# A change to a kernel

A Trainium2 kernel in raw Bass. Each change is traced through the code before it is run; then its result is given, and at the end why.

## The inputs

From the reference program:

~~~python
D_MODEL = 1024
BATCH = 1
SEQ = 512
DEPTH = 1
GRID_W = 64
CTX_LEN = 256
FF_HALF = 2816
F_GROUPS = 4
F_GROUP_DIM = 128
F_WIDTH = F_GROUPS * F_GROUP_DIM
M_HEADS = 4
M_HEAD_DIM = 256
M_WIDTH = M_HEADS * M_HEAD_DIM
CONV_K = 3
CHUNK = 128
N_ADA = 9
EPS = 1e-6
COL_F = 0
COL_Q = COL_F + F_WIDTH
COL_K = COL_Q + M_WIDTH
COL_V = COL_K + M_WIDTH
COL_O = COL_V + M_WIDTH
COL_GATES = COL_O + M_WIDTH
COL_BR = COL_GATES + 4 * M_HEADS
IN_WIDTH = COL_BR + 2 * D_MODEL
DN_HEADS = 8
DN_HEAD_DIM = 128
DN_DIM = DN_HEADS * DN_HEAD_DIM
DN_CHUNK = 64
CONV_WIDTH = 4
SGU_GROUPS = 8
SGU_GROUP_DIM = 128
SGU_DIM = SGU_GROUPS * SGU_GROUP_DIM
SGU_CHUNK = 128
N_GROUPS = 4
EXPERTS_PER_GROUP = 4
N_EXPERTS = N_GROUPS * EXPERTS_PER_GROUP
TOP_K_IN_GROUP = 2
EXPERT_FF = 256
DEEPNORM_ALPHA = (2.0 * DEPTH) ** 0.25
DEEPNORM_BETA = (8.0 * DEPTH) ** -0.25
LN_EPS = 1e-5
NORM_EPS = 1e-6
PROJ_SIZES = (3 * DN_DIM, DN_DIM, DN_HEADS, DN_HEADS, 2 * SGU_DIM, D_MODEL, D_MODEL)
def setup_inputs(seed=0):
    out = dict(first_inputs(seed))
    for name, value in second_inputs(seed + 1).items():
        if name != "x":
            out[name + "_2"] = value
    return out
def setup_inputs(seed=0):
    import zlib
    import numpy as np
    out = dict(_drawn_inputs(seed))
    spreads = {}
    factors = {'conv_b': 36.957,
     'head_g': 2.782,
     'sgu_ln_g_2': 5.486,
     'sgu_ln_b_2': 30.532,
     'router_group_b_2': 6.702,
     'router_expert_b_2': 29.398,
     'ln2_b_2': 2.851,
     'dn_norm_g_2': 2.803,
     'spatial_b_2': 2.76}
    for name, (base, spread) in spreads.items():
        noise = np.random.default_rng([zlib.crc32(name.encode()), seed]).standard_normal(out[name].shape)
        drawn = base * np.exp(spread * noise) if base else spread * noise
        out[name] = __import__('jax').numpy.asarray(drawn.astype(out[name].dtype))
    for name, factor in factors.items():
        out[name] = (out[name] * factor).astype(out[name].dtype)
    return out
~~~

## The kernel

This version passes the check below. Parts that the changes do not touch are left out, as marked.

~~~python
import contextlib
import numpy as np
import concourse.bass as bass
from concourse import mybir
F32 = mybir.dt.float32
F32R = mybir.dt.float32r
ALU = mybir.AluOpType
ACT = mybir.ActivationFunctionType
ds = bass.ds
P = 128
D = 1024
KT = D // P
T = 512
TC = 256
W = T + TC
# ... lines 16 to 19 left out
DH = 256
# ... lines 21 to 32 left out
RING_RAW, RING_W = 6, 6
ALPHA = 2.0 ** 0.25
# ... lines 35 to 40 left out
TMP = CONST + 4608
MAIN = TMP + 5 * W * 4 + 1024
# ... lines 43 to 47 left out
PARAM_AT = {}
_at = 0
for _n, _s in PARAM_SIZES:
    PARAM_AT[_n] = _at
# ... lines 52 to 59 left out
START = {}
# ... lines 61 to 67 left out
class Stage:
    def __init__(self, e, name):
        self.e, self.nc, self.name, self.used = e, e.nc, name, []
    def sem(self, name):
        s = self.nc.alloc_semaphore(f"{self.name}_{name}")
        self.used.append(s)
        return s
    def sb(self, name, shape, offset, dt=F32):
        size = int(np.prod(shape[1:])) * 4
        assert offset + size <= LIMIT, (self.name, name, offset + size - LIMIT)
        return self.nc.alloc_sbuf_tensor_at(f"{self.name}_{name}", shape, dt, offset=offset)
# ... lines 79 to 154 left out
def pe_feature_major(e, p, kt, ntile, xh, xl, ctx, between=None, ready=None, half=None):
    done = None
    order = [(n, k) for k in range(kt) for n in range(ntile)] if ready is not None else \
# ... lines 158 to 175 left out
def pe_token_major(e, p, ncol, xh, xl, ctx):
    done = None
    for t in range(NCH + (NCC if ctx else 0)):
        bank = e.bank[2 * p + t // 2] if t < NCH else e.bank[4 + p]
        out = bank[:, (t % 2) * ncol:(t % 2 + 1) * ncol]
        for k in range(KT):
            col = slice(k * ncol, (k + 1) * ncol)
            tok = slice(t * P, (t + 1) * P)
# ... lines 184 to 187 left out
def parts_of(w):
    return [(slice(0, T), 0)] + ([(slice(T, W), 1)] if w == W else [])
NSTRIP = 4
SLOT = 2 * P
EARLY = 9
PER_STEP = 3
class Conditioning:
    def __init__(self, e):
        self.e, self.st = e, Stage(e, "cond")
        self.SC = self.st.sb("sc", [P, KT, 32], MAIN + 141312)
        self.PS = self.st.sb("ps", [P, 2], MAIN + 142336)
        self.ring = [self.st.sb(f"ring{r}", [P, KT * SLOT], MAIN + r * 8192) for r in range(PER_STEP)]
        self.part = [self.st.sb(f"part{r}", [P, SLOT], TMP + 4 * W * 4 + r * SLOT * 4) for r in range(4)]
        self.landed = [self.st.sem(f"landed{r}") for r in range(PER_STEP)]
        self.used, self.parted, self.turned, self.mixed, self.chain = (
            self.st.sem(n) for n in ("used", "parted", "turned", "mixed", "chain"))
        self.steps = (ADA * D // SLOT - EARLY) // PER_STEP
        assert EARLY + PER_STEP * self.steps == ADA * D // SLOT
    def product(self, out, w):
        for k in range(KT):
            q = 32 * (k % NSTRIP)
            last = self.e.nc.tensor.matmul(out[q:q + 32, :], self.SC[:, k, :], w[:, k * SLOT:(k + 1) * SLOT],
                                           start=k < NSTRIP, stop=k >= KT - NSTRIP)
        return last
    def turn(self, out, part):
        for t in range(2):
            last = self.e.nc.tensor.matmul(out[:, 2 * t:2 * t + 2], part[:, t * P:(t + 1) * P], self.PS[:, :],
                                           start=True, stop=True)
        return last
    def shift(self, n0, n, src):
        at = PARAM_AT["b_ada"] + 2 * n0
        return self.e.nc.vector.tensor_tensor(
            self.e.mods[:, 2 * n0:2 * (n0 + n), :], src.rearrange("p (m s) -> p m s", s=2),
            self.e.params[:, at:at + 2 * n].unsqueeze(2).to_broadcast([P, 2 * n, 2]), ALU.add)
    def gains(self, before, after):
        e, V = self.e, self.e.nc.vector
        for s in range(2):
            for j in before:
                at, g = (3 * j + 1) * KT, PARAM_AT["norm_g"] + 2 * j * KT
                last = V.scalar_tensor_tensor(e.gs[:, j, :, s], e.mods[:, at:at + KT, s], 1.0, e.params[:, g:g + KT],
                                              ALU.add, ALU.mult)
            for j in after:
                at, g = (3 * j + 2) * KT, PARAM_AT["norm_g"] + (2 * j + 1) * KT
# ... lines 231 to 236 stand in the diff
        for r in range(PER_STEP):
            if i > 1:
                sp.wait_ge(self.used, PER_STEP * (i - 2) + r + 1)
            sp.dma_start(self.ring[r][:, :], self.e.dram["w_ada"][EARLY + PER_STEP * (i - 1) + r]
                         ).then_inc(self.landed[r], 16)
    def pe(self, pe, i):
        if i > 1:
            pe.wait_ge(self.parted, PER_STEP * (i - 1))
            for r in range(PER_STEP):
                n = PER_STEP * (i - 2) + r
                last = self.turn(self.e.bank[7][:, SLOT + 4 * r:SLOT + 4 * r + 4], self.part[n % 4])
            last.then_inc(self.turned, 1)
        if i <= self.steps:
            for r in range(PER_STEP):
                pe.wait_ge(self.landed[r], 16 * i)
                if i > 1 and r == PER_STEP - 1:
                    pe.wait_ge(self.mixed, i - 1)
                self.product(self.out(r), self.ring[r]).then_inc(self.used, 1)
    def act(self, act, i):
        if i <= self.steps:
            for r in range(PER_STEP):
                n = PER_STEP * (i - 1) + r
                act.wait_ge(self.used, PER_STEP * i)
                if n >= 4:
                    act.wait_ge(self.turned, (n - 4) // PER_STEP + 1)
                self.e.nc.scalar.activation(self.part[n % 4][:, :], self.out(r), ACT.Copy).then_inc(self.parted, 1)
    def dve(self, dve, i):
        if i > 1:
            dve.wait_ge(self.turned, i - 1)
            self.shift(EARLY + PER_STEP * (i - 2), PER_STEP, self.e.bank[7][:, SLOT:SLOT + 4 * PER_STEP]
                       ).then_inc(self.mixed, 1)
        if i > self.steps:
            dve.wait_ge(self.mixed, self.steps)
            self.gains((1, 2), (0, 1, 2)).then_inc(self.chain, 1)
class FirstNorm:
    def __init__(self, e, uh, ul):
# ... lines 273 to 292 stand in the diff
        sp.dma_start(e.params[:, :], e.dram["params"]).then_inc(self.params_in, 16)
        sp.dma_start(e.ident[:, :], e.dram["ident"]).then_inc(self.params_in, 16)
        sp.dma_start(e.cond.PS[:, :], e.dram["strip_sel"]).then_inc(self.params_in, 16)
# ... lines 296 to 334 stand in the diff
            nc.scalar.activation(e.whi[p][:, :], e.raw[p][:, :], ACT.Copy).then_inc(e.w_hi, 1)
        act.wait_ge(self.params_in, 48)
        act.wait_ge(self.consts_set, 1)
        for s, n in enumerate(("c", "c_ctx")):
            at = PARAM_AT[n]
            nc.scalar.activation(e.cond.SC[:, :, s], e.params[:, at:at + KT], ACT.Silu).then_inc(self.silu, 1)
        for k in range(KT):
            act.wait_ge(self.x_in[2 * k // KT], 16)
            if k >= 2:
                act.wait_ge(self.summed, k - 1)
            nc.scalar.activation(self.sq[k % 2][:, :], self.x[:, k, :], ACT.Square).then_inc(self.squared, 1)
        act.wait_ge(self.mean_ready, 1)
        for c, s in parts_of(W):
# ... lines 348 to 358 stand in the diff
            for c, s in parts_of(W):
                last = nc.scalar.activation(self.t[k % 4][:, c], self.x[:, k, c], ACT.Identity,
                                            scale=e.gs[:, 0, k, s:s + 1], bias=e.mods[:, k, s:s + 1])
# ... lines 362 to 370 stand in the diff
        def low(p):
            dve.wait_ge(e.w_hi, p + 1)
            V.tensor_tensor(e.wlo[p][:, :], e.raw[p][:, :], e.whi[p][:, :].bitcast(F32), ALU.subtract
                            ).then_inc(e.w_split, 1)
        V.memset(e.one_col[:, :], 1.0)
# ... lines 376 to 378 left out
        V.memset(e.cond.SC[:, :, :], 0.0)
# ... lines 380 to 382 left out
            if k == 0:
                V.tensor_copy(self.acc[:, :], self.sq[0][:, :]).then_inc(self.summed, 1)
            else:
                dve.wait_ge(self.summed, k)
                V.tensor_tensor(self.acc[:, :], self.acc[:, :], self.sq[k % 2][:, :], ALU.add).then_inc(self.summed, 1)
# ... lines 388 to 409 stand in the diff
        if squares:
            self.sq = [st.sb(f"run_sq{r}", [P, w], TMP + r * W * 4) for r in range(2)]
            self.squared = st.sem("run_squared")
        self.acc = st.sb("run_acc", [P, w], TMP + 4 * W * 4)
        self.summed = st.sem("run_summed")
# ... lines 415 to 428 left out
class NormFront:
    def __init__(self, e, name, w, y, uh, ul, seg, acc=None, post=None, pre=None, rstd=None, store=None):
        self.e, self.st, self.w, self.y, self.uh, self.ul = e, Stage(e, name), w, y, uh, ul
        self.acc, self.post, self.pre, self.store, self.rstd = acc, post, pre, store, rstd
        self.after = e.summed if e.block is not None else None
# ... lines 434 to 436 left out
        self.mean_ready, self.std_ready, self.rstd_ready, self.scaled, self.added, self.squared, self.sq_summed, \
            self.normed, self.hi_ready, self.lo_ready, self.kept, self.stored = (self.st.sem(n) for n in (
                "mean_ready", "std_ready", "rstd_ready", "scaled", "added", "squared", "sq_summed", "normed",
                "hi_ready", "lo_ready", "kept", "stored"))
    def r(self, n, s):
        if self.rstd is not None:
            return self.rstd[:, slice(T, W) if s else slice(0, T)]
        bank = self.e.bank[(4, 6)[n] + s]
# ... lines 445 to 457 left out
    def pe(self, pe):
# ... lines 459 to 466 left out
        if self.pre is not None:
            pe.wait_ge(self.std_ready, 1)
# ... lines 469 to 474 left out
    def act(self, act):
        nc, e = self.e.nc, self.e
        def root(n):
            for c, s in parts_of(self.w):
                last = nc.scalar.activation(self.r(n, s), self.r(n, s), ACT.Sqrt, bias=e.eps[:, 0:1])
            last.then_inc(self.std_ready, 1)
# ... lines 481 to 502 left out
    def dve(self, dve):
        nc, e, y = self.e.nc, self.e, self.y
        def scale(k, gain, j, done, n):
            for c, s in parts_of(self.w):
                last = nc.vector.scalar_tensor_tensor(self.t(k, s, n), y[:, k, c], gain[:, j, k, s:s + 1], self.r(n, s),
                                                      ALU.mult, ALU.mult)
            last.then_inc(done, 1)
        def invert(n):
            dve.wait_ge(self.std_ready, n + 1)
# ... lines 512 to 515 left out
        if self.post is not None:
# ... lines 517 to 521 left out
            for k in range(KT):
# ... lines 523 to 528 left out
                dve.wait_ge(self.scaled, k + 1)
# ... lines 530 to 539 left out
        if self.pre is not None:
            scale(0, e.gs, self.pre, self.normed, 1)
            for k in range(KT):
                if k + 1 < KT:
                    if k + 1 >= self.ring:
                        dve.wait_ge(self.lo_ready, k + 2 - self.ring)
                    scale(k + 1, e.gs, self.pre, self.normed, 1)
                dve.wait_ge(self.hi_ready, k + 1)
                for c, s in parts_of(self.w):
                    last = nc.vector.scalar_tensor_tensor(self.ul[:, k, c], self.t(k, s, 1),
                                                          e.mods[:, 3 * self.pre * KT + k, s:s + 1],
# ... lines 551 to 558 left out
def ffn(e, name, up, down, w, htiles, uh, ul, y, hid_at, front=None, late_load=None, cond=None):
    st = Stage(e, name)
# ... lines 561 to 565 left out
    silu_ready, hi_ready, lo_ready, loaded = (st.sem(n) for n in ("silu_ready", "hi_ready", "lo_ready", "loaded"))
# ... lines 567 to 572 left out
    with block_of(e) as block:
        @block.sync
        def _(sp):
            if front is not None:
                front.sp(sp)
            fed = sp_span[0]
            if cond is not None:
                for i in range(1, cond.steps + 1):
                    feed_sp(e, sp, (fed, fed + 1))
                    if i == 1:
                        sp.wait_ge(front.normed, KT)
                    fed += 1
                    cond.sp(sp, i)
# ... lines 586 to 595 left out
        def _(pe):
            if front is not None:
                front.pe(pe)
            for half in range(2):
                def up_slot(nm, i, p, g, ih, gh, ready=None):
                    pe_slot_begin(e, pe, g)
                    pe_feature_major(e, p, KT, 2, uh, ul, ctx, ready=ready).then_inc(e.slot_done, 1)
                g0, g1 = START[f"{up}{half}"]
                if front is not None and half == 0:
# ... lines 605 to 611 stand in the diff
                        slots(pe, g0 + 1, g1, up_slot)
                else:
                    slots(pe, g0, g1, up_slot)
                def down_slot(nm, i, p, g, ih, gh, ready=None):
                    pe_slot_begin(e, pe, g)
                    pe_feature_major(e, p, htiles, 1, hh, hl, ctx, ready=ready).then_inc(e.slot_done, 1)
# ... lines 618 to 621 left out
        def _(act):
            if front is not None:
                front.act(act)
            for half in range(2):
# ... lines 626 to 635 left out
                g0, g1 = START[f"{up}{half}"]
                if cond is not None and half == 0:
                    for g in range(g0, g1):
                        slots(act, g, g + 1, silu_slot)
                        if 1 <= g - g0 <= cond.steps + 1:
                            cond.act(act, g - g0)
                else:
                    slots(act, g0, g1, silu_slot)
            slots(act, *START[f"{down}1"], lambda nm, i, p, g, ih, gh: running.act(act, tile_at(y, i), i, p, g))
        @block.vector
        def _(dve):
            if front is not None:
                front.dve(dve)
                dve.wait_ge(e.slot_done, a + 1)
            if cond is None:
                running.dve_start(dve)
            for half in range(2):
# ... lines 653 to 657 left out
                        last = nc.vector.tensor_tensor(v[p][:, T:W], sil[p][:, T:W], e.bank[4 + p][:, TC:2 * TC],
                                                       ALU.mult)
                    last.then_inc(e.acc_free, 1)
                    dve.wait_ge(hi_ready, n + 1)
                    nc.vector.tensor_tensor(tile_at(hl, i), v[p][:, :], tile_at(hh, i).bitcast(F32), ALU.subtract
                                            ).then_inc(lo_ready, 1)
# ... lines 664 to 669 stand in the diff
                    running.dve_start(dve)
                else:
                    slots(dve, g0, g1, mul_slot)
                def out_slot(nm, i, p, g, ih, gh):
                    dve.wait_ge(e.slot_done, g + 1)
                    yv = tile_at(y, i)
# ... lines 676 to 687 left out
    if front is not None:
        front.st.close()
    if cond is not None:
        cond.st.close()
# ... lines 692 to 753 left out
        for st in r.stages:
            st.close()
def project_1(e, uh, ul, K, Q, V, XF, bias_tok, front, rows):
    st = Stage(e, "proj")
# ... lines 758 to 760 left out
    bias_in, tap_done, silu_done, spilled = (st.sem(n) for n in ("bias_in", "tap_done", "silu_done", "spilled"))
# ... lines 762 to 768 left out
    with block_of(e) as block:
        @block.sync
        def _(sp):
            front.sp(sp)
            sp.wait_ge(front.lo_ready, KT)
# ... lines 774 to 782 left out
        def _(pe):
# ... lines 784 to 794 left out
            slots(pe, *START["gates"], fm(1, True, ready=lambda k: pe.wait_ge(front.lo_ready, k + 1)))
# ... lines 796 to 803 left out
        def _(act):
            g0 = START["gates"][0]
            at = PARAM_AT["bgate"]
            front.act(act)
            act.wait_ge(e.slot_done, g0 + 1)
            act.wait_ge(front.stored, 16)
            nc.scalar.activation(GR[:, 0:T], e.bank[2 * (g0 % 2)][:, :], ACT.Identity, bias=e.params[:, at:at + 1])
            nc.scalar.activation(GR[:, T:W], e.bank[4 + g0 % 2][:, 0:TC], ACT.Identity,
                                 bias=e.params[:, at:at + 1]).then_inc(e.acc_free, 1)
# ... lines 813 to 899 left out
class Fourier:
    def __init__(self, e, XF, yh, yl, at, c_at, uh, ul):
        self.e, self.st, self.XF, self.yh, self.yl, self.uh, self.ul = e, Stage(e, "four"), XF, yh, yl, uh, ul
        sb = self.st.sb
# ... lines 904 to 906 left out
        self.const_in, self.ab_psum, self.ab_ready, self.y_psum, self.y_part, self.hi_ready, self.lo_ready, self.u_in = (
            self.st.sem(n) for n in ("const_in", "ab_psum", "ab_ready", "y_psum", "y_part", "hi_ready", "lo_ready",
                                     "u_in"))
        self.dft_in = [self.st.sem(f"dft_in{s}") for s in range(2)]
# ... lines 911 to 972 left out
class ScanRows:
    def __init__(self, e, GR, LF, B, RM, ZERO, MP, GC, AE):
        self.e, self.st = e, Stage(e, "rows")
        self.GR, self.LF, self.B, self.RM, self.ZERO, self.MP, self.GC, self.AE = GR, LF, B, RM, ZERO, MP, GC, AE
        self.pre_ready, self.abs_ready, self.exp_ready, self.ln_ready, self.rows_ready, self.col_psum, self.col_ready, \
            self.chain = (self.st.sem(n) for n in ("pre_ready", "abs_ready", "exp_ready", "ln_ready", "rows_ready",
# ... lines 979 to 983 left out
    def act_gates(self, act):
# ... lines 985 to 988 left out
        nc.scalar.activation(self.RM[:, :], self.B[:, :], ACT.Exp, scale=-1.0).then_inc(self.exp_ready, 1)
# ... lines 990 to 1035 left out
        for m, (rows, bank, at) in enumerate(((self.LF, 6, 0), (self.B, 6, n * R), (self.GR, 7, 0))):
# ... lines 1037 to 1048 left out
def scan(e, Q, K, V, C, S, HT, RM, LF, GC, AE, DEC, SEL, MASK, tnum_at, four):
    st = Stage(e, "scan")
# ... lines 1051 to 1065 left out
    RD = [st.sb(f"rd{r}", [P, 2, MH], tnum_at + 2 * 4128 + r * 32) for r in range(2)]
    sel_in, zeroed, dec_psum, dec_ready, turned, kept, bc_done, w1_done, wm_done, sw_done, kw_done, num_done, inter_done, aged, upd_done,         c_done, t_done, rd_done, h_first, h_scaled, h_again, chain = (
            st.sem(n) for n in ("sel_in", "zeroed", "dec_psum", "dec_ready", "turned", "kept", "bc_done", "w1_done",
# ... lines 1069 to 1081 left out
    with block_of(e) as block:
# ... lines 1083 to 1094 left out
        def _(pe):
            def turn(n):
                kind, c, m = turns[n]
                cc, out = slice(c * P, (c + 1) * P), e.bank[2 + n % 4]
                if n >= 4:
                    pe.wait_ge(kept, n - 3)
                for t in range(4):
                    if kind == "k":
                        last = nc.tensor.transpose(out[:, t * P:(t + 1) * P], K[:, 4 * m + t, cc], e.ident[:, :])
                    else:
                        for k in range(2):
                            last = nc.tensor.matmul(out[:, t * P:(t + 1) * P], K[:, 2 * t + k, cc], Q[:, 2 * t + k, cc],
                                                    start=k == 0, stop=k == 1)
                last.then_inc(turned, 1)
# ... lines 1109 to 1166 left out
        def _(act):
            def keep(n):
                kind, c, m = turns[n]
                act.wait_ge(turned, n + 1)
                out = S[:, c, :, :] if kind == "s" else K[:, 4 * m:4 * m + 4, c * P:(c + 1) * P]
                nc.scalar.activation(out, e.bank[2 + n % 4][:, :].rearrange("p (m c) -> p m c", c=P), ACT.Copy,
                                     scale=DH ** -0.5).then_inc(kept, 1)
            def weigh(g):
# ... lines 1175 to 1180 left out
                nc.scalar.activation(WM[:, :, :], W1[:, :, :], ACT.Exp, scale=-1.0).then_inc(wm_done, 1)
                if upd[g]:
# ... lines 1183 to 1186 left out
                    for h in range(MH):
                        last = nc.scalar.activation(KW[g % 2][:, h, :].rearrange("p (t c) -> p t c", c=P),
                                                    K[:, 2 * h:2 * h + 2, c:c + P], ACT.Copy,
                                                    scale=WM[:, h, end:end + 1])
# ... lines 1191 to 1202 left out
            def settle(g):
# ... lines 1204 to 1206 left out
                for h in range(MH):
                    last = nc.scalar.activation(HT[:, ch, h * DH:(h + 1) * DH], TN[r][:, h, 0:DH], ACT.Copy,
                                                scale=RD[r][:, 1, h:h + 1])
# ... lines 1210 to 1246 left out
        def _(dve):
# ... lines 1248 to 1252 left out
            def shift(g):
                j, d, c, ch, end = where(g)
                dve.wait_ge(bc_done, g + 1)
                if g:
                    dve.wait_ge(wm_done, g)
                for h in range(MH):
                    at = ch * R + 32 * d + h
                    last = nc.vector.scalar_tensor_tensor(W1[:, h, :], e.bank[g % 2][:, h * P:(h + 1) * P],
                                                          GC[:, at:at + 1], MASK[:, d * P:(d + 1) * P],
                                                          ALU.subtract, ALU.add)
                last.then_inc(w1_done, 1)
# ... lines 1264 to 1320 left out
class TurnGate:
    def __init__(self, e, name, x, heads, rstd, gain, gate, oh, ol, factor=None):
        self.e, self.st, self.heads, self.wide, self.factor = e, Stage(e, name), heads, D // heads, factor
        self.x, self.rstd, self.gain, self.gate, self.oh, self.ol = x, rstd, gain, gate, oh, ol
# ... lines 1325 to 1328 left out
        self.chain, self.ms_ready, self.sd_ready, self.scaled, self.turned, self.v_ready, self.hi_ready, self.lo_ready = (
            self.st.sem(n) for n in ("chain", "ms_ready", "sd_ready", "scaled", "turned", "v_ready", "hi_ready",
                                     "lo_ready"))
    def dve_norm(self, dve):
# ... lines 1333 to 1361 left out
        last.then_inc(self.scaled, 1)
# ... lines 1363 to 1368 left out
    def pe(self, pe, i):
        e = self.e
        pe.wait_ge(self.scaled, 1)
        if i:
            pe.wait_ge(self.v_ready, 2 * i)
        for n in range(2):
# ... lines 1375 to 1377 left out
            last.then_inc(self.turned, 1)
# ... lines 1379 to 1382 left out
    def dve(self, dve, i):
# ... lines 1384 to 1386 left out
        for n in range(2):
            dve.wait_ge(self.turned, 2 * i + n + 1)
# ... lines 1389 to 1400 left out
        return pe_feature_major(e, p, KT, 2, xh, xl, False, between=norm and (lambda: norm.pe(pe, i)), ready=ready)
# ... lines 1402 to 1429 left out
def product_gate_split(e, seg, xh, xl, gate, other, yh, yl, ready=None, pe_last=None, act_last=None):
    st = Stage(e, seg + "_s")
    nc = e.nc
    t_ready, v_ready, hi_ready = (st.sem(n) for n in ("t_ready", "v_ready", "hi_ready"))
# ... lines 1434 to 1460 left out
        return pe_feature_major(e, p, KT, 2, xh, xl, False, ready=ready)
# ... lines 1462 to 1464 left out
def product_out(e, seg, xh, xl, out, res, res_src, res_after, squares, ready):
    st = Stage(e, seg)
    res_in = st.sem("res_in")
# ... lines 1468 to 1495 left out
class DeltaRows:
    def __init__(self, e, GR, R, SEL, COL, GL, at):
        self.e, self.st, self.GR, self.R, self.SEL, self.COL, self.GL = e, Stage(e, "drows"), GR, R, SEL, COL, GL
# ... lines 1499 to 1501 left out
        self.sel_in, self.x_ready, self.abs_ready, self.exp_ready, self.ln_ready, self.beta_ready, self.g_ready, \
            self.kd_pre, self.rows_ready, self.col_psum, self.col_ready, self.gl_ready, self.chain = (
                self.st.sem(n) for n in ("sel_in", "x_ready", "abs_ready", "exp_ready", "ln_ready", "beta_ready",
# ... lines 1505 to 1508 left out
    def act_rows(self, act):
# ... lines 1510 to 1517 left out
        nc.scalar.activation(t2[:, :], t1[:, :], ACT.Exp, scale=-1.0).then_inc(self.exp_ready, 1)
# ... lines 1519 to 1570 left out
def project_delta(e, xh, xl, QF, KF, KT_, VT, GR, RQ, CN, CK, front, rows, at, R, SEL, COL, GL, LMASK, DMASK, areas, reload):
    st = Stage(e, "proj2")
# ... lines 1573 to 1577 left out
    con_done, tap_done, silu_done, spilled, turned, kept, squared, r2_done, rr_done, chain = (
        st.sem(n) for n in ("con_done", "tap_done", "silu_done", "spilled", "turned", "kept", "squared", "r2_done",
                            "rr_done", "chain"))
    a, b = START["gates2"][0], START["wqkv2"][1]
    g0, g1 = START["wqkv2"]
# ... lines 1583 to 1601 left out
    LM0, PB, KD, KBE, S, X1, XT1, QK1, QK2, N1, WT, VN = (
        halves(n, units) for n in ("lm0", "pb", "kd", "kbe", "s", "x1", "xt1", "qk1", "qk2", "n1", "wt", "vn"))
# ... lines 1604 to 1607 left out
    s = {n: sd.sem(n) for n in names}
# ... lines 1609 to 1628 left out
    half_done = st.sem("half_done")
    with block_of(e) as block:
        @block.sync
        def _(sp):
            feed_sp(e, sp, (sp_span[0], sp_span[0] + 1))
            front.sp(sp)
            sp.wait_ge(front.lo_ready, KT)
# ... lines 1636 to 1645 left out
            wait(sp, "scaled", ALL)
            reload(sp)
        @block.gpsimd
        def _(pool):
# ... lines 1650 to 1662 left out
            def scale(c, x):
                wait(pool, "o_psum", 2 * (c - 1) + x + 1)
                wait(pool, "v_psum", 2 * (c - 1) + x + 1)
                hh = slice(4 * x, 4 * x + 4)
                kt, vt = KT_[:, c, hh, :], VT[:, c, hh, :]
                for out, src, col in ((four(KD[x]), kt, COL[:, c, 3, hh]), (four(KBE[x]), kt, CK[:, c, hh]),
                                      (vt, vt, COL[:, c, 1, hh])):
                    last = nc.gpsimd.tensor_tensor(out, src, col.unsqueeze(2).to_broadcast([P, 4, P]), ALU.mult)
                last.then_inc(s["scaled"], 1)
# ... lines 1672 to 1694 left out
        def _(pe):
# ... lines 1696 to 1702 left out
            def turn_slot(i):
                for n in range(2):
                    if n == 0:
                        pe.wait_ge(silu_done, i + 1)
                    else:
                        pe.wait_ge(e.acc_free, g0 + i + 1)
# ... lines 1709 to 1716 left out
                    last.then_inc(turned, 1)
            slots(pe, *START["gates2"], fm(1, ready=lambda k: pe.wait_ge(front.lo_ready, k + 1)))
# ... lines 1719 to 1781 left out
            def turn(c, m, x):
                wait(pe, "p_ready", step(c, m + 1, x) + 1)
                for n in range(4):
                    last = nc.tensor.transpose(head(e.bank[x], n), head(XT[c % 2][x], n), e.ident[:, :])
                last.then_inc(s["t_psum"], 1)
# ... lines 1787 to 1795 left out
            def keys(c, x):
                wait(pe, "xt_ready", step(c, LAST, x) + 1)
                wait(pe, "scaled", 2 * c + x + 1)
# ... lines 1799 to 1878 left out
        def _(act):
# ... lines 1880 to 1882 left out
            def begin(i):
                p = (g0 + i) % 2
                if i:
                    act.wait_ge(e.acc_free, g0 + i)
                for n in range(2):
                    if i == NS - 1 and n == 0:
                        act.wait_ge(half_done, 1)
                    else:
                        act.wait_ge(e.slot_done, g0 + i + 1)
                    nc.scalar.activation(con[n][:, :], e.bank[2 * p + n][:, :], ACT.Copy,
                                         scale=column_of(e, conv_w + 72, i, n)).then_inc(con_done, 1)
            def finish(i):
                for n in range(2):
                    act.wait_ge(tap_done, 6 * i + 3 * n + 3)
                    if i > NQK:
                        act.wait_ge(turned, 2 * i - 1 + n)
                    nc.scalar.activation(target(i, n), con[n][:, :], ACT.Silu
                                         ).then_inc(e.acc_free if n else silu_done, 1)
            def square(i):
                for n in range(2):
                    act.wait_ge(turned, 2 * i + n + 1)
# ... lines 1904 to 1911 left out
            def decay(c, x):
                wait(act, "dec", 2 * c + x + 1)
                nc.scalar.activation(EA[:, :], EA[:, :], ACT.Exp)
                nc.scalar.activation(EB[:, :], EB[:, :], ACT.Exp, scale=-1.0).then_inc(s["dec_exp"], 1)
# ... lines 1916 to 1924 left out
            def turn(c, m, x):
                wait(act, "t_psum", tstep(c, m, x) + 1)
                wait(act, "xy_psum", step(c, m, x) + 1)
                nc.scalar.activation(X[c % 2][x][:, :], e.bank[x][:, :], ACT.Copy).then_inc(s["x_ready"], 1)
# ... lines 1929 to 1936 left out
            def inter(c, x):
                wait(act, "i_psum", 2 * c + x + 1)
                wait(act, "scaled", 2 * c + x + 1)
                for n in range(4):
                    h = 4 * x + n
                    last = nc.scalar.activation(VT[:, c, h, :], head(out_banks[x][0], n), ACT.Copy,
                                                scale=COL[:, c, 2, h:h + 1])
# ... lines 1944 to 1986 left out
        def _(dve):
# ... lines 1988 to 2003 left out
            def keep(i):
                for n in range(2):
                    m = 2 * i + n - DNH
                    dve.wait_ge(turned, 2 * i + n + 1)
# ... lines 2008 to 2114 left out
def sgu_project(e, xh, xl, VT, LNP, UG, space):
    st = Stage(e, "sguv")
# ... lines 2117 to 2121 left out
    ln_in, gelu_done, var_ready, std_ready, chain = (st.sem(n) for n in ("ln_in", "gelu_done", "var_ready", "std_ready",
# ... lines 2123 to 2126 left out
    with block_of(e) as block:
# ... lines 2128 to 2148 left out
        def _(act):
# ... lines 2150 to 2159 left out
            nc.scalar.activation(rs[:, :], mv[:, :, 1], ACT.Sqrt, bias=e.eps[:, 1:2]).then_inc(std_ready, 1)
# ... lines 2161 to 2167 left out
        def _(dve):
# ... lines 2169 to 2182 left out
            dve.wait_ge(std_ready, 1)
# ... lines 2184 to 2192 left out
class Spatial:
    def __init__(self, e, VT, UG, WS, SB, gh, gl):
        self.e, self.st = e, Stage(e, "spat")
# ... lines 2196 to 2200 left out
        self.ws_in, self.w_ready, self.mixed, self.t_ready, self.v_ready, self.hi_ready, self.lo_ready = (
            self.st.sem(n) for n in ("ws_in", "w_ready", "mixed", "t_ready", "v_ready", "hi_ready", "lo_ready"))
# ... lines 2203 to 2250 left out
class OutRows:
    def __init__(self, e, yh, yl, X, XR, LN1, at):
        self.e, self.st, self.yh, self.yl, self.ready = e, Stage(e, "late"), yh, yl, None
        self.X, self.XR, self.LN1 = X, XR, LN1
        self.a, self.b = START["w_out2"]
        sb = self.st.sb
# ... lines 2257 to 2264 left out
        self.flat_ready, self.logits_turned = self.st.sem("flat_ready"), self.st.sem("logits_turned")
        self.res_in, self.rw_in, self.ln_in, self.res_turned, self.res_rows, self.rwh_ready, self.rwl_ready, \
            self.gw_ready, self.const_psum, self.turned, self.hi_ready, self.lo_ready, self.routed, self.mv_ready, \
            self.sd_ready, self.chain, self.half_row, self.row_ready = (self.st.sem(n) for n in (
# ... lines 2269 to 2292 left out
    def act_residual(self, act, n):
        t, half = n // 2, n % 2
        act.wait_ge(self.res_turned, n + 1)
        self.e.nc.scalar.activation(self.X[:, t, half * 512:(half + 1) * 512], self.e.bank[4 + n % 4][:, :], ACT.Copy,
                                    scale=ALPHA).then_inc(self.res_rows, 1)
# ... lines 2298 to 2303 left out
    def pe(self, pe):
        nc, e = self.e.nc, self.e
        def product(p, t, k):
            out = e.bank[2 * p + t // 2][:, (t % 2) * 256:(t % 2 + 1) * 256]
            col, tok = slice(k * 256, (k + 1) * 256), slice(t * P, (t + 1) * P)
            nc.tensor.matmul(out, self.yh[:, k, tok], e.whi[p][:, col], start=k == 0, stop=False)
            nc.tensor.matmul(out, self.yh[:, k, tok], e.wlo[p][:, col], start=False, stop=False)
            return nc.tensor.matmul(out, self.yl[:, k, tok], e.whi[p][:, col], start=False, stop=k == KT - 1)
        def turn(i):
            pe.wait_ge(e.acc_free, self.a + i + 1)
            if i:
                pe.wait_ge(self.lo_ready, 2 * i)
            else:
                pe.wait_ge(self.res_rows, 2 * NCH)
            for n in range(2):
                for t in range(NCH):
                    last = nc.tensor.transpose(e.bank[4 + n][:, t * P:(t + 1) * P],
                                               self.X[:, t, (2 * i + n) * P:(2 * i + n + 1) * P], e.ident[:, :])
                last.then_inc(self.turned, 1)
# ... lines 2323 to 2369 left out
    def act(self, act):
# ... lines 2371 to 2375 left out
        for i in range(self.b - self.a):
            if i:
                act.wait_ge(self.routed, i)
            for n in range(2):
                act.wait_ge(self.turned, 2 * i + n + 1)
# ... lines 2381 to 2456 left out
class Grouping:
    def __init__(self, e, late, tok, dest, gsel):
        self.e, self.st, self.late = e, Stage(e, "route"), late
# ... lines 2460 to 2477 left out
        self.const_in, self.e1_pre, self.e1_ready, self.e2_pre, self.e2_ready, self.mg_ready, self.count_psum, \
            self.dest_ready, self.rec_ready, self.gsel_ready, self.chain = (
                self.st.sem(n) for n in ("const_in", "e1_pre", "e1_ready", "e2_pre", "e2_ready", "mg_ready", "count_psum",
                                         "dest_ready", "rec_ready", "gsel_ready", "chain"))
        self.late_chain = self.st.sem("late_chain")
# ... lines 2483 to 2517 left out
        V = nc.vector
# ... lines 2519 to 2587 left out
        V, done = self.e.nc.vector, [0]
# ... lines 2589 to 2598 left out
def moe(e, lead, late):
    nc = e.nc
    st = Stage(e, "moe")
# ... lines 2602 to 2623 left out
    landed = [st.sem(f"landed{r}") for r in range(RING_RAW)]
    xb_in = [st.sem(f"xb_in{r}") for r in range(2)]
    out_done = [st.sem(f"out_done{r}") for r in range(2)]
    init_done, scattered, lnp_in, hi_done, lo_done, pe_slot, silu_done, gate_done, pe_turn, hh_done, hl_done, \
        x_turn, xh_done, xs_ready, evac_done, stat_done, mv_done, sd_done, rs_done, rows_done, gain_done, y_done = (
            st.sem(n) for n in ("init_done", "scattered", "lnp_in", "hi_done", "lo_done", "pe_slot",
# ... lines 2630 to 2632 left out
    order = []
# ... lines 2634 to 2909 left out
def layout_stream(w, kt, ntile, order=None):
# ... lines 2911 to 2931 left out
def layout_inputs(i):
# ... lines 2933 to 2940 left out
    order = (0, 2, 1, 3)
    dram["gates"] = layout_stream(pad_rows([gt[:, 4 * m:4 * m + 4] for m in order]), KT, 1)
    params = {
# ... lines 2944 to 3041 left out
    e.params, e.mods = resident("params", [P, NPARAM]), resident("mods", [P, ADA * KT, 2])
    e.gs, e.gg = resident("gs", [P, 3, KT, 2]), resident("gg", [P, 3, KT, 2])
    e.ident, e.ones, e.mean_ones = (resident(n, [P, P]) for n in ("ident", "ones", "mean_ones"))
    e.one_col, e.eps = resident("one_col", [P, 1]), resident("eps", [P, 2])
    e.bank = [nc.alloc_psum_tensor(f"bank{b}", [P, 512], F32) for b in range(8)]
# ... lines 3047 to 3050 left out
def program(nc, dram):
# ... lines 3052 to 3054 left out
    n1 = FirstNorm(e, uh, ul)
    y = nc.alloc_sbuf_tensor_at("y_a", [P, KT, W], F32, offset=MAIN)
    xr = nc.alloc_sbuf_tensor_at("xr", [P, KT, W], F32, offset=MAIN + 24576)
    with one_block(e):
        acc = ffn(e, "fa", "gu_a", "dn_a", W, HTILES, uh, ul, y, MAIN + 73728, front=n1, late_load=(xr, dram["x"]),
                  cond=e.cond)
# ... lines 3061 to 3063 left out
        K, V, Q = at("K", [P, KT, W], 74752), at("V", [P, NCH + NCC, D + MH], 99328), at("Q", [P, KT, T], 124032)
# ... lines 3065 to 3073 left out
    S, HT = at("S", [P, NCH, MH, P], 41216), at("HT", [P, NCH, D], 58368)
# ... lines 3075 to 3097 left out
    with one_block(e):
# ... lines 3099 to 3106 left out
        COL, GL = at("COL", [P, NCH, 4, DNH], 125952), at("GL", [P, DNH, NCH], 126464)
# ... lines 3108 to 3163 left out
~~~

## The check

Each version is built for the chip and then run in the instruction-level simulator with its race detector on. The run must end, and the outputs must be finite and agree with the reference within bounds. A version can fail by a data race, a semaphore race, a deadlock, NaN or inf, wrong values, a read of memory that it has not written, or a refusal by the build. The simulator fills memory that was never written with NaN and refuses most reads of bytes that still belong to an earlier tile.

## Change 1, to the kernel above

~~~diff
--- before.py
+++ after.py
@@ -231,6 +231,13 @@
                 last = V.scalar_tensor_tensor(e.gg[:, j, :, s], e.mods[:, at:at + KT, s], 1.0 if j == 1 else 0.5,
                                               e.params[:, g:g + KT], ALU.mult, ALU.mult)
         return last
+    def first_gains(self, j):
+        e, k = self.e, slice(2 * j, 2 * j + 2)
+        for s in range(2):
+            g = PARAM_AT["norm_g"] + 2 * j
+            last = e.nc.vector.scalar_tensor_tensor(e.gs[:, 0, k, s], e.mods[:, KT + 2 * j:KT + 2 * j + 2, s], 1.0,
+                                                    e.params[:, g:g + 2], ALU.add, ALU.mult)
+        return last
     def out(self, r):
         return self.e.bank[6 + r // 2][:, (r % 2) * SLOT:(r % 2 + 1) * SLOT]
     def sp(self, sp, i):
@@ -273,20 +280,26 @@
         self.e, self.uh, self.ul = e, uh, ul
         e.cond = Conditioning(e)
         self.st = st = Stage(e, "n1")
-        self.ada = [st.sb(f"ada{r}", [P, KT * SLOT], MAIN + 24576 + r * 8192) for r in range(EARLY)]
-        self.part = [st.sb(f"part{r}", [P, SLOT], MAIN + 98304 + r * SLOT * 4) for r in range(EARLY)]
+        room = dict(zip([r for j in range(KT // 2) for r in (j, KT // 2 + j)] + [KT],
+                        [73728 + n * 8192 for n in range(7)] + [40960, 131072]))
+        self.ada = [st.sb(f"ada{r}", [P, KT * SLOT], MAIN + room[r]) for r in range(EARLY)]
+        self.part = [st.sb(f"part{r}", [P, SLOT], MAIN + (64512 + r * SLOT * 4 if r < KT else 139264)) for r in range(EARLY)]
         self.x = st.sb("x", [P, KT, W], MAIN)
         self.sq = [st.sb(f"sq{r}", [P, W], TMP + r * W * 4) for r in range(2)]
         self.acc, self.rstd = st.sb("acc", [P, W], TMP + 2 * W * 4), st.sb("rstd", [P, W], TMP + 4 * W * 4)
         self.t = [st.sb(f"t{r}", [P, W], TMP + r * W * 4) for r in range(4)]
         self.landed = [st.sem(f"landed{r}") for r in range(EARLY)]
         self.x_in = [st.sem(f"x_in{h}") for h in range(2)]
+        self.late_set = self.st.sem("late_set")
         (self.params_in, self.used, self.parted, self.turned, self.silu, self.consts_set, self.chain, self.squared,
          self.summed, self.mean_ready, self.std_ready, self.rstd_ready, self.scaled, self.gains_set, self.normed,
          self.hi_ready, self.lo_ready) = (st.sem(n) for n in (
              "params_in", "used", "parted", "turned", "silu", "consts_set", "chain", "squared", "summed", "mean_ready",
              "std_ready", "rstd_ready", "scaled", "gains_set", "normed", "hi_ready", "lo_ready"))
-        self.out = [e.bank[r // 2][:, (r % 2) * SLOT:(r % 2 + 1) * SLOT] for r in range(EARLY)]
+        self.order = [r for j in range(KT // 2) for r in (j, KT // 2 + j)] + [KT]
+        self.places = {r: e.bank[n // 2][:, (n % 2) * SLOT:(n % 2 + 1) * SLOT] for n, r in enumerate(self.order)}
+        self.places[KT] = e.bank[6][:, 0:SLOT]
+        self.out = [self.places[r] for r in range(EARLY)]
         assert EARLY * SLOT == (2 * KT + 2) * P
     def sp(self, sp):
         e = self.e
@@ -296,39 +309,50 @@
         for h in range(2):
             kk = slice(h * KT // 2, (h + 1) * KT // 2)
             sp.dma_start(self.x[:, kk, :], e.dram["x"][:, kk, :]).then_inc(self.x_in[h], 16)
-        for r in range(EARLY):
-            if r == EARLY - 1:
+        for n, r in enumerate(self.order):
+            if n == 4:
                 sp.dma_start(e.raw[0][:, :], e.dram["gu_a0"][0]).then_inc(e.w_landed[0], 16)
             sp.dma_start(self.ada[r][:, :], e.dram["w_ada"][r]).then_inc(self.landed[r], 16)
         sp.dma_start(e.raw[1][:, :], e.dram["gu_a0"][1]).then_inc(e.w_landed[1], 16)
     def pe(self, pe):
         nc, e = self.e.nc, self.e
-        def turn(out, r0, r1):
-            pe.wait_ge(self.parted, r1)
-            for r in range(r0, r1):
-                last = e.cond.turn(out[:, 4 * (r - r0):4 * (r - r0) + 4], self.part[r])
-            return last
+        def turn(j):
+            pe.wait_ge(self.parted, 2 * j + 2)
+            if j == 1:
+                pe.wait_ge(self.std_ready, 1)
+            if j >= 2:
+                pe.wait_ge(self.chain, j - 1)
+            for r in (j, KT // 2 + j):
+                last = e.cond.turn(e.bank[5 + 2 * (j % 2)][:, 4 * r:4 * r + 4], self.part[r])
+            last.then_inc(self.turned, 1)
         pe.wait_ge(self.silu, 2)
         pe.wait_ge(self.params_in, 48)
-        for r in range(EARLY):
+        for n, r in enumerate(self.order[:-1]):
             pe.wait_ge(self.landed[r], 16)
             e.cond.product(self.out[r], self.ada[r]).then_inc(self.used, 1)
-            if r == 0:
+            if n == 0:
                 pe.wait_ge(self.summed, KT)
                 for c, s in parts_of(W):
                     last = nc.tensor.matmul(e.bank[6 + s][:, 0:c.stop - c.start], e.mean_ones[:, :], self.acc[:, c],
                                             start=True, stop=True)
                 last.then_inc(self.mean_ready, 1)
-            if r in (3, 5, 7):
-                turn(e.bank[5][:, 4 * (r - 3):4 * (r - 1)], r - 3, r - 1)
-            if r == 7:
-                turn(e.bank[5][:, 24:32], 6, 8).then_inc(self.turned, 1)
-        turn(e.bank[7][:, 0:4], 8, 9).then_inc(self.turned, 1)
+            if n in (3, 5, 7):
+                turn((n - 3) // 2)
+        turn(3)
+    def pe_late(self, pe, i):
+        e = self.e
+        if i == 0:
+            pe.wait_ge(self.landed[KT], 16)
+            e.cond.product(self.out[KT], self.ada[KT]).then_inc(self.used, 1)
+        else:
+            pe.wait_ge(self.parted, EARLY)
+            e.cond.turn(e.bank[7][:, 32:36], self.part[KT]).then_inc(self.turned, 1)
+            pe.wait_ge(self.late_set, 1)
     def act(self, act):
         nc, e = self.e.nc, self.e
-        def parts(r0, r1):
-            act.wait_ge(self.used, r1)
-            for r in range(r0, r1):
+        def parts(n0, n1):
+            act.wait_ge(self.used, n1)
+            for r in self.order[n0:n1]:
                 nc.scalar.activation(self.part[r][:, :], self.out[r], ACT.Copy).then_inc(self.parted, 1)
         def high(p):
             act.wait_ge(e.w_landed[p], 16)
@@ -348,11 +372,14 @@
             last = nc.scalar.activation(self.acc[:, c], e.bank[6 + s][:, 0:c.stop - c.start], ACT.Sqrt,
                                         bias=e.eps[:, 0:1])
         last.then_inc(self.std_ready, 1)
-        for r in range(0, 8, 2):
-            parts(r, r + 2)
+        parts(0, 2)
         high(0)
-        act.wait_ge(self.gains_set, 1)
+        parts(2, 4)
         for k in range(KT):
+            if k in (2, 4):
+                parts(2 + k, 4 + k)
+            if k % 2 == 0:
+                act.wait_ge(self.gains_set, k // 2 + 1)
             act.wait_ge(self.scaled, k + 1)
             if k >= 4:
                 act.wait_ge(self.lo_ready, k - 3)
@@ -362,9 +389,8 @@
             last.then_inc(self.normed, 1)
             act.wait_ge(self.normed, k + 1)
             nc.scalar.activation(self.uh[:, k, :], self.t[k % 4][:, :], ACT.Copy).then_inc(self.hi_ready, 1)
-            if k == 0:
-                parts(8, 9)
         high(1)
+        parts(8, 9)
     def dve(self, dve):
         nc, e = self.e.nc, self.e
         V = nc.vector
@@ -388,22 +414,32 @@
         dve.wait_ge(self.std_ready, 1)
         V.reciprocal(self.rstd[:, :], self.acc[:, :]).then_inc(self.rstd_ready, 1)
         dve.wait_ge(self.rstd_ready, 1)
+        def scale(k):
+            V.tensor_tensor(self.x[:, k, :], self.x[:, k, :], self.rstd[:, :], ALU.mult).then_inc(self.scaled, 1)
+        def first_mods(j):
+            dve.wait_ge(self.turned, j + 1)
+            for r in (j, KT // 2 + j):
+                last = e.cond.shift(r, 1, e.bank[5 + 2 * (j % 2)][:, 4 * r:4 * r + 4])
+            last.then_inc(self.chain, 1)
+            dve.wait_ge(self.chain, j + 1)
+            e.cond.first_gains(j).then_inc(self.gains_set, 1)
+        scale(0)
+        first_mods(0)
+        scale(1)
+        low(0)
+        scale(2)
         for k in range(KT):
-            V.tensor_tensor(self.x[:, k, :], self.x[:, k, :], self.rstd[:, :], ALU.mult).then_inc(self.scaled, 1)
-        dve.wait_ge(self.turned, 1)
-        e.cond.shift(0, 8, e.bank[5][:, 0:32]).then_inc(self.chain, 1)
-        dve.wait_ge(self.chain, 1)
-        e.cond.gains((0,), ()).then_inc(self.gains_set, 1)
-        low(0)
-        for k in range(KT):
+            if k + 3 < KT:
+                scale(k + 3)
+            if k % 2 == 0 and k < 6:
+                first_mods(k // 2 + 1)
             dve.wait_ge(self.hi_ready, k + 1)
             V.tensor_tensor(self.ul[:, k, :], self.t[k % 4][:, :], self.uh[:, k, :].bitcast(F32), ALU.subtract
                             ).then_inc(self.lo_ready, 1)
-            if k == 2:
-                dve.wait_ge(self.turned, 2)
-                e.cond.shift(8, 1, e.bank[7][:, 0:4]).then_inc(self.chain, 1)
-                dve.wait_ge(self.chain, 2)
         low(1)
+    def dve_late(self, dve):
+        dve.wait_ge(self.turned, 5)
+        self.e.cond.shift(8, 1, self.e.bank[7][:, 32:36]).then_inc(self.late_set, 1)
 class RunningSum:
     def __init__(self, e, st, w, squares):
         self.e, self.squares = e, squares
@@ -605,7 +641,11 @@
                     slots(pe, g0, g0 + 1, lambda *s: up_slot(*s, ready=lambda k: pe.wait_ge(front.lo_ready, k + 1)))
                     if cond is not None:
                         for g in range(g0 + 1, g1):
+                            if g - g0 == 1:
+                                front.pe_late(pe, 0)
                             slots(pe, g, g + 1, up_slot)
+                            if g - g0 == 1:
+                                front.pe_late(pe, 1)
                             if g - g0 <= cond.steps + 1:
                                 cond.pe(pe, g - g0)
                     else:
@@ -664,6 +704,8 @@
                 g0, g1 = START[f"{up}{half}"]
                 if cond is not None and half == 0:
                     for g in range(g0, g1):
+                        if g - g0 == 1:
+                            front.dve_late(dve)
                         if 1 <= g - g0 <= cond.steps + 1:
                             cond.dve(dve, g - g0)
                         slots(dve, g, g + 1, mul_slot)
~~~

### Trace

1. Hunks in order.
 - `first_gains(j)`: writes `gs[:, 0, 2j:2j+2, s]` from `mods[8+2j..]` and `params`.
 - `FirstNorm.__init__`: new offsets for `ada` and `part`, new semaphore `late_set`, `order`, `places`; `out` moves from banks 0-4 to banks 0-3 plus bank 6.
 - `sp`: `ada` loads follow `order`, with `raw[0]` before position 4.
 - `pe`, `pe_late`: four paired turns alternate banks 5 and 7; strip 8 is deferred into the ffn.
 - `act`: `parts` count positions in `order`; `gains_set` is awaited per pair; `parts(8, 9)` goes last.
 - `dve`, `dve_late`: scaling, mods and low parts are interleaved; strip 8's shift goes late.
 - ffn PE and DVE loops: calls to the late pieces.

2. Indices. `order` is 0,4,1,5,2,6,3,7,8. Position n uses bank n//2, half n%2, so positions 0-7 fill banks 0-3. `places[KT]` is overwritten with bank 6, columns 0:256. `turn(j)` waits `parted` 2j+2, which covers positions 2j and 2j+1, exactly strips j and 4+j. `shift(r, 1, ...)` writes `mods[2r:2r+2]`: for j=1 these are 2:4 and 10:12. `first_gains(1)` reads `mods[10:12]` and `norm_g`+2. The four pairs cover all of `gs[:, 0]`, the range of the removed `gains((0,), ())`.

3. Bytes, relative to `MAIN`. `ada` 0,4,1,5,2,6,3 fill 73728 to 131072; `ada[7]` is 40960 to 49152; `ada[8]` is 131072 to 139264. `part` 0-7 fill 64512 to 72704, `part[8]` 139264 to 140288. `SC` begins at 141312, so nothing reaches it, and `x` ends at 24576. None of the new tiles overlap each other.

4. Do `uh`/`ul` writes strike live strips? Their offsets are left out. If they fill 24576 to 49152 and 49152 to 73728, `ada[7]` touches `uh` tiles 5-7 (tile 5 begins at 39936) and `part[0]` starts exactly at `ul` tile 5. ACT writes `uh[5]` after `parts(6, 8)`, which waits `used` 8, hence after `ada[7]` was read. DVE writes `ul[5]` at k=5, after `first_mods(3)` waited `turned` 4, hence after all eight parts were read. Under that layout both overlaps are ordered.

5. Hidden tiles start at 73728, over the strips. ACT reaches its first slot only after `parts(8, 9)`, which waits `used` 9, so every `ada` has been read. `part[8]` lies 65536 bytes into that area. DVE's first tile is written before `dve_late`; tile 0 of either half is far below that address if the halves are 11 tiles of 3072 bytes each (`hl` tile 0 at 107520). Later DVE tiles follow the wait on `turned` 5. ACT's part of a later slot needs slot 1, and its hidden write follows DVE's product for that tile, issued after `dve_late`. The exact tile declaration is left out.

6. Could the interleaving deadlock? First trip: PE issues products 0-3, the first followed by the mean product on `summed` 8. ACT `parts(0, 2)` needs `used` 2 and gives `parted` 2. `turn(0)` gives `turned` 1. DVE has done `scale(0)` and finishes `first_mods(0)`: `chain` 1, `gains_set` 1. `scale(1)`, then `low(0)` waits `w_hi` 1, supplied by `high(0)`, which precedes `parts(2, 4)` on ACT. No cycle here.

7. Next trips. After product 5, PE's `turn(1)` needs `parted` 4 and `std_ready`; both precede ACT's k loop. DVE k=0 does `scale(3)` and `first_mods(1)` on `turned` 2. ACT k=2 runs `parts(4, 6)` on `used` 6, already issued ahead of `turn(1)`; then `turn(2)` has `parted` 6 and `chain` 1. DVE k=2 waits `turned` 3 while ACT has supplied those parts before needing anything from DVE k=2. ACT k=4 runs `parts(6, 8)` on `used` 8, issued before `turn(2)`, ahead of its wait for `lo_ready` 1. `turn(3)` gets `parted` 8 and `chain` 2; DVE k=4 gets `turned` 4 and gives `gains_set` 4 before ACT k=6.

8. `scaled`: DVE has issued scales 0-2 before the loop and k+3 inside it, the last, 7, at k=4. ACT k=3 needs `scaled` 4, given at the start of DVE k=0; k=7 needs 8, given at DVE k=4. The t ring still waits `lo_ready` k-3.

9. Bank conflicts. The Trainium skill's PSUM page says any two engines in one bank and quadrant at once collide, even in other columns. ACT reads bank 0 after `used` 2, both halves written; banks 1, 2 and 3 follow at 4, 6 and 8. DVE reads bank 5 for j=0 while PE may write bank 7 for j=1. `turn(2)` returns to bank 5 after `chain` 1, `turn(3)` to bank 7 after `chain` 2. The mean occupied bank 7 until ACT's square root; `turn(1)` waits `std_ready`. Each turn is a complete group with `start=True, stop=True`, so clearing the bank's bits spoils no open sum.

10. First slot: banks 0, 1, 4 if g0 is even. Its first trip waits `lo_ready` 1; that needs `hi_ready` 1, behind `parts(0, 2)` and `parts(2, 4)`, so banks 0 and 1 are drained. Slot 1 uses 2, 3 and 5, after slot 0 consumed `lo_ready` 8; `parts(6, 8)` and the bank 5 shift at DVE k=2 are older.

11. Late strip. PE finishes slot 0's issue, waits `landed[8]`, writes bank 6 (the mean there was read long before). ACT `high(1)` stands ahead of `parts(8, 9)`, so DVE `low(1)` and slot 1's weights do not wait on `used` 9. PE then waits `parted` 9, turns into bank 7 columns 32:36, and waits `late_set`. DVE reaches `dve_late` after slot 0's product, whose ACT work follows `parts(8, 9)`. PE is past slot 1, so `turned` 5 arrives.

12. Is there a race with `cond.pe(pe, 1)`? It writes bank 6 columns 0:256 and 256:512 and bank 7 columns 0:256, including 32:36. `pe.wait_ge(self.parted, EARLY)` closes bank 6 and `pe.wait_ge(self.late_set, 1)` closes bank 7.

13. The removed DVE wait on `chain` 2 leaves `mods[16:18]` to be read later by `gains`. The Trainium skill's VectorE page warns that a same-engine read after write needs a semaphore. Here PE waits `late_set`, then makes the `cond` turns that DVE awaits through `cond.turned`, before `gains`; the order is transitive.

14. Remaining: `ring` loads over `x` wait `front.normed` 8, when all x tiles have been read. `acc` and `t[2]` share bytes; the reciprocal is done (`rstd_ready`) before any `scaled`. Operands have the form and engines of the earlier shift and gains calls, on as many columns or fewer. One more semaphore is small growth; the total is not visible.

15. Weighing: no fault follows from the printed lines. The riskiest new access is the late turn into bank 7 under the conditioning output, closed by `pe.wait_ge(self.late_set, 1)`; next is `ada[7]` and `part` under `uh`/`ul`, whose offsets are left out. The forecast is a pass.

Verdict before the run: it passes the check (chance of passing: 87 in 100).

### Result

The version passed the check. It also gave the right result on a Trainium2 chip.

## Why change 1 passed

A near version failed with a data race:

~~~text
RaceCondition: Single-core race (core 0)
READ(ul_a_65) without proper synchronization with prior op WRITE(n1_part8_92) which is Activation instruction #47, but this READ is only synchronized with Activation instructions through #46.
Prior Instruction I-2976 : ACT Activation wait:S[n1_used]>=9 out=[dt.float32@n1_part8_92_set:[[256, 128], [1, 256]]] in=[dt.float32@bank6_set:[[512, 128], [1, 256]], 0, 1, 0] func=ActivationFunctionType.Copy  update:S[n1_parted]++1
[cut]
~~~

From that version to this one:

~~~diff
--- before.py
+++ after.py
@@ -284,5 +284,5 @@
                         [73728 + n * 8192 for n in range(7)] + [40960, 131072]))
         self.ada = [st.sb(f"ada{r}", [P, KT * SLOT], MAIN + room[r]) for r in range(EARLY)]
-        self.part = [st.sb(f"part{r}", [P, SLOT], MAIN + 64512 + r * SLOT * 4) for r in range(EARLY)]
+        self.part = [st.sb(f"part{r}", [P, SLOT], MAIN + (64512 + r * SLOT * 4 if r < KT else 139264)) for r in range(EARLY)]
         self.x = st.sb("x", [P, KT, W], MAIN)
         self.sq = [st.sb(f"sq{r}", [P, W], TMP + r * W * 4) for r in range(2)]
@@ -642,7 +642,9 @@
                     if cond is not None:
                         for g in range(g0 + 1, g1):
-                            if g - g0 <= 2:
-                                front.pe_late(pe, g - g0 - 1)
+                            if g - g0 == 1:
+                                front.pe_late(pe, 0)
                             slots(pe, g, g + 1, up_slot)
+                            if g - g0 == 1:
+                                front.pe_late(pe, 1)
                             if g - g0 <= cond.steps + 1:
                                 cond.pe(pe, g - g0)
~~~

The easiest break was the home of strip 8's part. Eight parts from 64512 end at 72704; a ninth in that row would fill 72704 to 73728. The near version's message pairs `WRITE(n1_part8_92)` with `READ(ul_a_65)`, so `ul` reaches into those bytes. With `ul` starting at 49152 (inferred; its offset is left out) they are the 256 context columns of tile 7.

That write waits `S[n1_used]>=9`, hence comes after slot 0, but `ul` is read by every later up slot. The reader is likely a matmul of slot 1: in the near version the `parted` wait stood only before slot 2, so PE knew ACT only through #46. A wait alone would order the accesses but leave part data in `ul` (not run).

`(64512 + r * SLOT * 4 if r < KT else 139264)` removes the overlap. Parts 0 to 7 may lie under `ul`, since `first_mods(3)` waits `turned` 4 before `ul[5]` is written.

The other differing lines move `front.pe_late(pe, 1)` ahead of `cond.pe(pe, 1)`, which reuses banks 6 and 7; `parted` 9 and `late_set` then order that reuse. No message shows a failure there (not run). The deciding rule, that a read must be ordered after a write of the same bytes, comes from the message.

The trace in hindsight. The forecast was right. Step 3 decided it by putting `part[8]` at 139264 to 140288, clear of the 64512 row; step 5 then found its new neighbours, the hidden tiles, ordered. Step 12 closed the second differing place, the reuse of banks 6 and 7. Step 15 ranked the bank 7 turn first and never noted that a ninth part in the old row would have lain in `ul` tile 7. Steps 4, 5 and 10 rested on assumed layouts or slot parity. The message settles that `ul` reaches into 72704 to 73728, which agrees with the layout step 4 assumed; the pass settles that the hidden tiles and slot banks meet no unordered access in the simulator.

To carry over. When a step is deferred past the start of a later phase, recheck each scratch buffer it still writes against what that phase keeps reading from those bytes, and check that the PSUM banks it uses are released before that phase's next user.
